# A change to a kernel

A Trainium2 kernel in raw Bass. Each change is traced through the code before it is run; then its result is given, and at the end why.

## The inputs

From the reference program:

~~~python
D_MODEL = 1024
BATCH = 1
SEQ = 512
DEPTH = 1
DEC_BATCH = 8
DEC_SEQ = 1
PAST_LEN = 4096
PAGE_SIZE = 128
MIX_WIDTH = D_MODEL
POOL_WIDTH = MIX_WIDTH // 2
POOL_GROUPS = 4
POOL_GROUP_DIM = POOL_WIDTH // POOL_GROUPS
POOL_WINDOWS = (2, 4, 8, 16)
POOL_BUF = max(POOL_WINDOWS) - 1
MLSTM_WIDTH = MIX_WIDTH - POOL_WIDTH
MLSTM_HEADS = 4
MLSTM_HEAD_DIM = MLSTM_WIDTH // MLSTM_HEADS
MLSTM_CHUNK = 64
N_MEM = 256
CA_HEADS = 4
CA_HEAD_DIM = D_MODEL // CA_HEADS
N_GROUPS = 4
EXPERTS_PER_GROUP = 4
N_EXPERTS = N_GROUPS * EXPERTS_PER_GROUP
TOP_K = 2
D_EXPERT = D_MODEL // 4
ALPHA = (2 * DEPTH) ** 0.25
BETA = (8 * DEPTH) ** -0.25
LN_EPS = 1e-5
GATE_OFF = POOL_WIDTH + 4 * MLSTM_WIDTH
IN_COLS = GATE_OFF + 2 * MLSTM_HEADS
kernel_name = "hymba_pool_mlstm_memxattn_hmoe_step"
F32 = jnp.float32
~~~

The reference program's inputs, by name, type and shape:

~~~text
x_prompt: float32 [1, 512, 1024]
x_sample: float32 [8, 1, 1024]
mem_prompt: float32 [1, 256, 1024]
cache_pool: float32 [1, 8, 15, 512]
state_mlstm_C: float32 [1, 8, 4, 128, 128]
state_mlstm_n: float32 [1, 8, 4, 128]
state_mlstm_m: float32 [1, 8, 4]
cache_mem_k: float32 [1, 8, 256, 4, 256]
cache_mem_v: float32 [1, 8, 256, 4, 256]
emb_ln_g: float32 [1024]
emb_ln_b: float32 [1024]
w_in: float32 [1, 1024, 2568]
b_i: float32 [1, 4]
b_f: float32 [1, 4]
pool_w: float32 [1, 4, 128, 128]
pool_scale: float32 [1, 512]
mlstm_norm_g: float32 [1, 512]
w_out: float32 [1, 1024, 1024]
ln1_g: float32 [1, 1024]
ln1_b: float32 [1, 1024]
ca_wq: float32 [1, 1024, 1024]
ca_wk: float32 [1, 1024, 1024]
ca_wv: float32 [1, 1024, 1024]
ca_wo: float32 [1, 1024, 1024]
ln2_g: float32 [1, 1024]
ln2_b: float32 [1, 1024]
w_gr: float32 [1, 1024, 4]
b_gr: float32 [1, 4]
w_er: float32 [1, 1024, 16]
b_er: float32 [1, 16]
w_gate: float32 [1, 16, 1024, 256]
w_up: float32 [1, 16, 1024, 256]
w_down: float32 [1, 16, 256, 1024]
ln3_g: float32 [1, 1024]
ln3_b: float32 [1, 1024]
~~~

## The kernel

This version passes the check below. Parts that the changes do not touch are left out, as marked.

~~~python
import numpy as np
import concourse.bass as bass
from concourse import mybir
from contextlib import ExitStack
F32 = mybir.dt.float32
BF16 = mybir.dt.bfloat16
U32 = mybir.dt.uint32
I32 = mybir.dt.int32
ALU = mybir.AluOpType
ACT = mybir.ActivationFunctionType
AX = mybir.AxisListType.X
D = 1024
NP_, NS = 512, 8
NTOK = NP_ + NS
TR = 128
# ... lines 16 to 19 left out
NQT = len(PROMPT)
LAST_NORM = [3, 0, 1, 2, 4]
KC = D // 128
H, HD = 4, 128
PW = 512
NPOOL = 15
# ... lines 26 to 32 left out
WR = 3
# ... lines 34 to 60 left out
GRP = [(0, 312), (312, 208)]
# ... lines 62 to 65 left out
PADC = 16
# ... lines 67 to 102 left out
def layer_kernel(nc, a, o):
    (o_xp, o_xs, o_ppool, o_pC, o_pn, o_pm, o_pmk, o_pmv, o_spool, o_sC, o_sn, o_sm) = o
    ctx = ExitStack()
    with ctx:
        def sb(name, shape, dt=F32):
            return ctx.enter_context(nc.sbuf_tensor(name, shape, dt))
        def sem(name):
            return ctx.enter_context(nc.semaphore(name))
# ... lines 111 to 114 left out
        sq2_d = dram("sq2_d", [NS, D])
# ... lines 116 to 123 left out
        wring = sb("wring", [128, WR, KC, 512])
# ... lines 125 to 144 left out
        P = sb("P", [128, 21038])
# ... lines 146 to 150 left out
        ident = con[:, 0:128]
# ... lines 152 to 156 left out
        uT = view(0, 4 * uw, "p (g c) -> p g c", g=4)
# ... lines 158 to 172 left out
        mixT = view(16878, 4160, "p (k c) -> p k c", k=KC)
        memn = view(16878, 2048, "p (m d) -> p m d", m=2)
# ... lines 175 to 224 left out
        gu_slots += [xT.rearrange("p k c -> p (k c)")[:, 0:2 * KC * DE], view(16878, 2 * KC * DE)]
# ... lines 226 to 228 left out
        gu = [x.rearrange("p (g k f) -> p g k f", g=2, k=KC) for x in gu_slots]
        dn = [view(2 * D * n, 2 * D, "p (f d) -> p f d", f=2) for n in range(WR)]
        dn += [mkT.rearrange("p k m -> p (k m)").rearrange("p (f d) -> p f d", f=2), mv[:, :, :]]
        cache = smp[0:NS * NPOOL, 0:512]
        un = smp[:, 0:512]
        qsn, ksn, vsn, n0 = [smp[0:NS, 512 * i:512 * (i + 1)] for i in range(1, 5)]
        qs2 = smp[0:NS, 0:D]
        ctxs = smp[:, 2048:2304]
        cross_rows = smp[0:NS, 1120:1120 + D]
# ... lines 238 to 260 left out
        chosen = smp[0:1, 2462:2462 + NSORT].bitcast(I32)
        eps = sb("eps", [128, 1])
        act_full, act_free, dve_full, dve_free = sem("act_full"), sem("act_free"), sem("dve_full"), sem("dve_free")
# ... lines 264 to 270 stand in the diff
        x3_centred, x3_scaled, last_ready, x_out, half_out = [sem(s) for s in ("x3_centred", "x3_scaled", "last_ready", "x_out", "half_out")]
        var_ready, rstd_ready = sem("var_ready"), sem("rstd_ready")
        out_done, beta_out = sem("out_done"), sem("beta_out")
# ... lines 274 to 291 left out
        sq2_out, kq_done = sem("sq2_out"), sem("kq_done")
# ... lines 293 to 321 left out
        at, used = {}, {}
        def wcols(w, c0, n=512):
            return w[0].rearrange("(k p) c -> p k c", p=128)[:, :, c0:c0 + n]
        BLOCKS = [("wk0", wcols(a["ca_wk"], 0)), ("wk1", wcols(a["ca_wk"], 512)),
# ... lines 326 to 332 left out
        BI = {name: i for i, (name, _) in enumerate(BLOCKS)}
# ... lines 334 to 375 left out
        def add_windows(add, g, link):
            src = uT[:, g]
            for j in range(g + 1):
                d, s = pp[:, j % 2], 1 << j
                ins = add(d[:, PADC:PADC + NP_], src[:, PADC:PADC + NP_], src[:, PADC - s:PADC + NP_ - s], ALU.add)
# ... lines 381 to 385 left out
        def _(pe):
            na, nd = [0], [0]
            def bank_a():
                k = na[0]
                na[0] += 1
# ... lines 391 to 393 left out
            def bank_d():
                k = nd[0]
                nd[0] += 1
                if k >= 3:
                    pe.wait_ge(dve_free, k - 2)
                return RING_D[k % 3]
            mm = nc.tensor.matmul
            def use_block(name):
                i = BI[name]
                pe.wait_ge(blk_in[i % WR], 16 * (i // WR + 1))
                return wring[:, i % WR]
            def contract(out, lhs, rhs, n=KC):
                for k in range(n):
                    last = mm(out, lhs(k), rhs(k), start=(k == 0), stop=(k == n - 1))
                return last
            def project(name, cts, src=xT, groups=GRP):
                w = use_block(name)
                for ct in cts:
                    for c0, cn in groups:
                        bk = bank_a()
                        last = contract(bk[:, 0:cn], lambda k: w[:, k, ct * 128:ct * 128 + 128],
# ... lines 415 to 424 stand in the diff
            def memory_block(name, m, between=None):
                w = wring[:, 0] if name == "wk0" else use_block(name)
                bk = bank_a()
                for k in range(KC):
                    if k == 5 and between:
                        between()
                    if name == "wk0" and m == 0 and k % 2 == 0:
                        if k < 6:
                            pe.wait_ge(wk_in[k // 2], 16)
                        else:
                            use_block(name)
                    last = mm(bk[:, :], memT[:, k, m * 128:m * 128 + 128], w[:, k, :], start=(k == 0), stop=(k == KC - 1))
                last.then_inc(act_full, 1)
                used[BI[name]] = (act_full, na[0])
                at["memory", name, m] = na[0]
            def transpose_cache():
                pe.wait_ge(cache_in, 16)
                bk = bank_d()
                n = NS * NPOOL
                for g in range(4):
                    last = nc.tensor.transpose(bk[:, g * n:g * n + n], cache[:, g * 128:g * 128 + 128], ident[0:n, 0:n])
                last.then_inc(dve_full, 1)
            def transpose_keys(m):
                pe.wait_ge(act_free, at["memory", "wk1", m])
                for q in range(2):
                    bk = bank_a()
                    for k in range(4):
                        last = nc.tensor.transpose(bk[:, k * 128:k * 128 + 128], mkn[:, m, (4 * q + k) * 128:(4 * q + k + 1) * 128], ident)
                    last.then_inc(act_full, 1)
            def transpose_x(t, ready, nth=None):
                pe.wait_ge(ready, t + 1 if nth is None else nth + 1)
                n = rows_of(t)
                for q in range(2):
                    bk = bank_a()
                    for k in range(4):
                        last = nc.tensor.transpose(bk[:, k * n:k * n + n], xn[0:n, t, (4 * q + k) * 128:(4 * q + k + 1) * 128], ident[0:n, 0:n])
                    last.then_inc(act_full, 1)
                at["x2 rows", t] = na[0]
            turn_memory(0, (bank_a(), bank_d()))
            second = (bank_a(), bank_d())
# ... lines 465 to 480 left out
            memory_block("wv1", 1)
            transpose_cache()
            transpose_x(4, x0_ready)
# ... lines 484 to 490 stand in the diff
                    for g in range(4):
                        k = 2 * g + j
                        last = mm(bk[32 * g:32 * g + 32, 0:cn], wg[:, 8 * k:8 * k + 32], xT[:, k, c0:c0 + cn], start=(j == 0), stop=(j == 1))
                last.then_inc(act_full, 1)
            gate_parts = na[0]
            def product(name, p, halves=(0, 1)):
                w, x = factors(name)[p]
                n = parts_width(name, p)
                if p == 1:
                    use_block(name)
# ... lines 501 to 509 left out
                for i in halves:
# ... lines 511 to 513 left out
                    bank = part_bank(name, p, i)
                    for k in range(4):
                        if name in ROWS:
                            last = mm(bank[:, 0:n], x[:, k, 128 * i:128 * i + 128], w[:, k, :], start=(k == 0), stop=(k == 3))
                        else:
                            last = mm(bank[:, 0:n], w[:, k, 128 * i:128 * i + 128], x[:, k, :], start=(k == 0), stop=(k == 3))
                    last.then_inc(part_full, 1)
                used[BI[name]] = (part_full, made[name, 4, 1] + 1)
            pe.wait_ge(dve_free, nd[0])
            product("q", 1)
            pe.wait_ge(act_free, gate_parts)
            for c0, cn in GRP:
                bk = bank_a()
                mm(bk[0:36, 0:cn], con[:, 340:376], parts[:, c0:c0 + cn], start=True, stop=True).then_inc(act_full, 1)
# ... lines 528 to 549 left out
            nc.tensor.transpose(bk[0:NS, 44:48], frow[:, NP_:NTOK], ident[0:4, 0:4]).then_inc(dve_full, 1)
            at["gcol"] = nd[0]
            for src in (qT, kT):
# ... lines 553 to 555 left out
                last.then_inc(dve_full, 1)
            pe.wait_ge(act_free, sample_values)
            bk = bank_d()
            for h in range(H):
                last = nc.tensor.transpose(bk[:, h * NS:h * NS + NS], vsn[:, h * 128:h * 128 + 128], ident[0:NS, 0:NS])
            last.then_inc(dve_full, 1)
            offs = [0]
            for t in range(NQT):
                offs.append(offs[-1] + NP_ - t * TR)
            def scores(h):
                for t in range(NQT):
                    bk = bank_d()
                    mm(bk[:, 0:NP_ - t * TR], kT[:, h, t * TR:t * TR + TR], qT[:, h, t * TR:NP_], start=True, stop=True).then_inc(dve_full, 1)
                    at["scores", h, t] = nd[0]
                bk = bank_d()
                for t in range(NQT):
                    last = nc.tensor.transpose(bk[:, t * 128:t * 128 + 128], kT[:, h, t * TR:t * TR + TR], ident)
                last.then_inc(dve_full, 1)
                at["keys", h] = nd[0]
            def numerators(h):
                for j in range(NQT):
                    pe.wait_ge(sel_done, NQT * h + j + 1)
                    bk = bank_a()
                    for i in range(j + 1):
                        c0 = offs[i] + (j - i) * TR
                        last = mm(bk[:, 0:HD + 1], pst[:, c0:c0 + TR], vn[:, i, h, :], start=(i == 0), stop=(i == j))
                    last.then_inc(act_full, 1)
                at["numerators", h] = na[0]
            def state(h):
                pe.wait_ge(dve_free, at["keys", h])
                bk = bank_d()
                for i in range(NQT):
                    mm(bk[:, 0:HD], vn[:, i, h, 0:HD], kw[:, i, :], start=(i == 0), stop=(i == NQT - 1))
                for i in range(NQT):
                    last = mm(bk[0:1, HD:2 * HD], vn[:, i, h, HD:HD + 1], kw[:, i, :], start=(i == 0), stop=(i == NQT - 1))
                last.then_inc(dve_full, 1)
                at["state", h] = nd[0]
            def transpose_heads(h, bk=None):
                pe.wait_ge(hn_ready, h + 1)
                bk = bk or bank_d()
                for t in range(NQT):
                    last = nc.tensor.transpose(bk[:, t * TR:t * TR + TR], hn[:, h % 2, t, 0:HD], ident)
# ... lines 598 to 604 stand in the diff
                last.then_inc(dve_full, 1)
                at["last u", i] = nd[0]
# ... lines 607 to 643 stand in the diff
                    bk = bank_d()
                    for k in range(KC):
                        if k == KC // 2 and between:
                            between()
                        last = mm(bk[:, :], src[:, k, START[t]:START[t] + TR], w[:, k, :], start=(k == 0), stop=(k == KC - 1))
                    last.then_inc(dve_full, 1)
                    used[BI[name]] = (dve_full, nd[0])
            def rows_samples(names, src):
                ws = [use_block(name) for name in names]
                bk = bank_a()
                for k in range(KC):
                    for g in range(4):
                        last = mm(bk[32 * g:32 * g + NS, 0:256], src[:, k, NP_:NTOK], ws[g // 2][:, k, g % 2 * 256:g % 2 * 256 + 256],
# ... lines 657 to 679 stand in the diff
            bk = bank_d()
            for h in range(H):
                last = nc.tensor.transpose(bk[0:NS, h * 128:h * 128 + 128], cq[:, h, :], ident)
            last.then_inc(dve_full, 1)
            rows_project(2, WO, mixT)
            transpose_x(1, x1_ready)
            pe.wait_ge(samples_dve, HEADS_READY)
            bk = bank_d()
            for h in range(H):
                last = nc.tensor.transpose(bk[:, h * NS:h * NS + NS], vsn[:, h * 128:h * 128 + 128], ident[0:NS, 0:NS])
            last.then_inc(dve_full, 1)
            samples_mixed = nd[0]
            rows_project(4, WO, mixT)
            transpose_x(2, x1_ready)
            pe.wait_ge(dve_free, samples_mixed)
            rows_samples(WO, mixT)
            for name in WO:
                used[BI[name]] = (act_full, na[0])
            pe.wait_ge(act_free, at["x2 rows", 2])
            pe.wait_ge(dve_free, nd[0])
            product("wq0", 1)
            transpose_x(4, x1_ready, 3)
            at["x1 prompt"] = na[0]
# ... lines 703 to 705 left out
            at["x1 turned"] = na[0]
# ... lines 707 to 712 left out
            for q in range(2):
                bk = bank_a()
                for k in range(4):
                    last = nc.tensor.transpose(bk[0:NS, k * 128:k * 128 + 128], qcT[:, 4 * q + k, NP_:NTOK], ident)
# ... lines 717 to 728 left out
            def transpose_probs(n):
# ... lines 730 to 733 left out
                last.then_inc(dve_full, 1)
# ... lines 735 to 758 left out
            def transpose_sample_scores():
# ... lines 760 to 763 left out
                last.then_inc(dve_full, 1)
                at["sample scores"] = nd[0]
            def transpose_sample_probs():
# ... lines 767 to 770 left out
                last.then_inc(dve_full, 1)
# ... lines 772 to 799 left out
            def router_rows(t, bk=None):
# ... lines 801 to 803 left out
                mm(bk[0:n, 0:20], lgT[:, t % 2, 0:n], con[:, 376:396], start=True, stop=True).then_inc(dve_full, 1)
                at.setdefault(("router rows", t), nd[0])
            def count_choices(n):
# ... lines 807 to 810 left out
                last.then_inc(dve_full, 1)
# ... lines 812 to 820 left out
            def count_last():
# ... lines 822 to 827 left out
                last.then_inc(dve_full, 1)
            def pick_tokens():
# ... lines 830 to 835 left out
                last.then_inc(dve_full, 1)
# ... lines 837 to 847 left out
            def spare():
                pe.wait_ge(act_free, na[0] - 2)
# ... lines 850 to 889 left out
            pe.wait_ge(act_free, na[0])
# ... lines 891 to 898 left out
            pe.wait_ge(act_free, na[0])
# ... lines 900 to 913 left out
            pe.wait_ge(dve_free, nd[0])
            pe.wait_ge(act_free, na[0])
# ... lines 916 to 997 left out
            with pe.If(over > 0):
                with pe.Fori(0, NE) as e:
                    pe.wait_ge(ov_w, e * 48 + 48)
                    for c in range(NCH):
                        n = e * NCH + c
                        pe.wait_ge(ov_x, n * 16 + 16)
                        for q in range(2):
                            for j in range(4):
                                kk = 4 * q + j
                                last = nc.tensor.transpose(ps[q][:, j * C:j * C + C], xg[:, 0, kk * 128:kk * 128 + 128], ident)
# ... lines 1008 to 1012 left out
                        for f in range(2):
                            last = nc.tensor.transpose(HT[0][:, f * C:f * C + C], hrow[:, 0, f * 128:f * 128 + 128], ident)
                        last.then_inc(ov_pe, 1)
                        pe.wait_ge(ov_dve, n * 4 + HIDDEN_COPIED)
                        for q in range(2):
                            for f in range(2):
                                last = mm(YB[q][:, :], hT[:, 0, f, :], dn[0][:, f, q * 512:q * 512 + 512], start=(f == 0), stop=(f == 1))
                        last.then_inc(ov_pe, 1)
        @block.sync
        def _(sp):
            def block_load(i):
                if i >= WR:
                    sp.wait_ge(*used[i - WR])
                sp.dma_start(wring[:, i % WR], BLOCKS[i][1]).then_inc(blk_in[i % WR], 16)
# ... lines 1027 to 1034 left out
                s = n % WS
                sp.dma_start(gu[s][:, 0], one_expert(gate_w, e)).then_inc(gu_in[s], 16)
                sp.dma_start(gu[s][:, 1], one_expert(up_w, e)).then_inc(gu_in[s], 16)
            def down_load(e, n):
# ... lines 1039 to 1045 stand in the diff
            block_load(1)
            xp = a["x_prompt"][0]
            for t in PROMPT:
                sp.dma_start(xn[:, t, :], xp[START[t]:START[t] + TR, :]).then_inc(x_in, 16)
            sp.dma_start(xn[0:NS, SAMPLES, :], a["x_sample"][:, 0, :]).then_inc(x_in, 16)
            sp.dma_start(gb[:, 0, :], a["emb_ln_g"].partition_broadcast(128)).then_inc(emb_in, 16)
            sp.dma_start(gb[:, 1, :], a["emb_ln_b"].partition_broadcast(128)).then_inc(emb_in, 16)
            block_load(2)
            sp.dma_start(cache, a["cache_pool"][0].rearrange("b r c -> (b r) c")).then_inc(cache_in, 16)
            for i in range(3, BI["wc0"] + 1):
                block_load(i)
            sp.wait_ge(act_full, at["pool"])
            for n in range(2):
# ... lines 1059 to 1068 stand in the diff
                kv_load(b - 1)
            kv_load(NS - 1)
            kv_load(NS)
            kv_load(NS + 1)
            kv_load(NS + 2)
            sp.wait_ge(*used[NB - WR])
# ... lines 1075 to 1080 left out
            for n in range(1, NFULL):
                sp.wait_ge(*used[NB - WR + n])
# ... lines 1083 to 1113 left out
            with sp.If(over > 0):
# ... lines 1115 to 1137 left out
                for t in range(NT):
                    n = rows_of(t)
                    sp.dma_start(centred3[0:n, t, :], x2_d[START[t]:START[t] + n, :]).then_inc(x_in, 16)
                for i, t in enumerate(LAST_NORM):
# ... lines 1142 to 1159 left out
        def _(act):
# ... lines 1161 to 1166 left out
                act.wait_ge(act_full, k + 1)
                return RING_A[k % 3]
            def link(ins):
# ... lines 1170 to 1176 stand in the diff
            act.dma_start(con[:, 128:COLS], a["consts"][:, 128:COLS]).then_inc(con_in, 16)
            def take_memory(name, hf, m):
                dstn = mkn if name == "k" else mv
# ... lines 1180 to 1218 left out
            act.wait_ge(small_in, 16 * 13)
# ... lines 1220 to 1229 left out
            A(trow[:, 0:NP_], trow[:, 0:NP_], ACT.Exp, scale=-1.0).then_inc(rows_act, 1)
# ... lines 1231 to 1236 left out
            for t in range(NQT):
                offs.append(offs[-1] + NP_ - t * TR)
            def take_projection(dstn, cts, scale, groups=GRP, off=0):
                for ct in cts:
                    for c0, cn in groups:
                        bk = full()
                        A(dstn[:, ct, off + c0:off + c0 + cn], bk[:, 0:cn], ACT.Copy, scale=scale).then_inc(act_free, 1)
            def weights(h):
# ... lines 1245 to 1247 left out
                for t in range(NQT):
                    bias = gcol[:, 4 * t + h:4 * t + h + 1]
                    A(wcol[:, t, h:h + 1], mb[:, NP_ - 1:NP_], ACT.Exp, bias=bias)
                    ins = A(pst[:, offs[t]:offs[t + 1]], mb[:, t * TR:NP_], ACT.Exp, bias=bias)
                    ins.then_inc(wexp_done, 1)
            def take_numerators(h):
                if h >= 2:
                    act.wait_ge(dve_full, at["heads", h - 2])
# ... lines 1256 to 1258 left out
            def take_og(cts):
                for ct in cts:
                    for c0, cn in GRP:
                        bk = full()
                        A(sgT[:, ct, c0:c0 + cn], bk[:, 0:cn], ACT.Exp, scale=-1.0).then_inc(act_free, 1)
# ... lines 1264 to 1266 left out
                link(A(x, x, ACT.Ln, bias=1.0))
                A(x, x, ACT.Exp, scale=-1.0).then_inc(sig_done, 1)
            weights(0)
# ... lines 1270 to 1290 stand in the diff
            def take_sample_rows(dstn):
                bk = full()
                for g in range(4):
# ... lines 1294 to 1304 left out
            for q in range(2):
                bk = full()
                A(qs2[:, q * 512:q * 512 + 512], bk[0:NS, :], ACT.Copy).then_inc(act_free, 1)
# ... lines 1308 to 1331 left out
            def take_router(t):
                n = rows_of(t)
                bk = full()
                if t >= 2:
                    act.wait_ge(dve_full, at["router rows", t - 2])
# ... lines 1337 to 1350 left out
            def turn_x(t):
                n = rows_of(t)
                act.wait_ge(x2_ready, t + 1)
                A(xturn[0:n, t], xn[0:n, t, :].rearrange("p (q k) -> p k q", k=KC), ACT.Copy).then_inc(x2_turned, 1)
# ... lines 1355 to 1432 left out
            for i, t in enumerate(LAST_NORM):
# ... lines 1434 to 1438 left out
                A(r, square3[0:n, t:t + 1], ACT.Sqrt, scale=1.0 / D, bias=eps[0:n, :]).then_inc(x3_root, 1)
# ... lines 1440 to 1445 left out
            act.dma_start(o_xp[0, START[t]:START[t] + TR, 512:D], centred3[:, t, 512:D]).then_inc(half_out, 16)
            with act.If(over > 0):
# ... lines 1448 to 1451 left out
                act.wait_ge(x_in, 80 + 16 * NT)
                for t in range(NT):
                    n = rows_of(t)
                    turned = centred3[0:n, t, :].rearrange("p (k q) -> p k q", k=KC)
                    A(xn[0:n, t, :].rearrange("p (q k) -> p k q", k=KC), turned, ACT.Copy, scale=ALPHA).then_inc(xa_ready, 1)
                for i, t in enumerate(LAST_NORM):
# ... lines 1458 to 1461 left out
                    A(rstd[0:n, t:t + 1], square3[0:n, t:t + 1], ACT.Sqrt, scale=1.0 / D, bias=eps[0:n, :]).then_inc(x3_root, 1)
        @block.vector
        def _(dve):
# ... lines 1465 to 1467 left out
            def full():
                k = nf[0]
                nf[0] += 1
                dve.wait_ge(dve_full, k + 1)
                return RING_D[k % 3]
            def link(ins):
                steps[0] += 1
                ins.then_inc(dve_step, 1)
                dve.wait_ge(dve_step, steps[0])
# ... lines 1477 to 1501 left out
            dve.wait_ge(x_in, 80)
# ... lines 1503 to 1505 left out
            def sum_weights(name, n, after=None):
# ... lines 1507 to 1511 left out
                if n == 1:
                    dve.wait_ge(blk_in[BI[name] % WR], 16 * (BI[name] // WR + 1))
# ... lines 1514 to 1581 left out
                sum_weights("q", n)
            bk = full()
            cT = bk[:, 0:4 * NS * NPOOL].rearrange("p (g b r) -> p g b r", g=4, b=NS)
            for g in range(4):
# ... lines 1586 to 1592 stand in the diff
            for p in STEPS[1:]:
                add_parts("q", p, qT, HD ** -0.5)
                if p in (2, 6, 7, 5):
                    sum_weights("k", {2: 1, 6: 2, 7: 3, 5: 4}[p])
# ... lines 1597 to 1600 left out
            link(V.tensor_tensor_scan(brow[:, 0:NP_], frow[:, 0:NP_], zrow[:, 0:NP_], 0.0, ALU.add, ALU.add))
            link(V.tensor_tensor(irow[:, 0:NP_], irow[:, 0:NP_], brow[:, 0:NP_], ALU.subtract))
            link(V.tensor_tensor_scan(mrow[:, 0:NP_], irow[:, 0:NP_], irow[:, 0:NP_], 0.0, ALU.max, ALU.max))
            link(V.tensor_tensor(trow[:, 0:NP_], brow[:, 0:NP_], mrow[:, 0:NP_], ALU.add))
            V.tensor_copy(colv[0:4, 11:12], trow[:, NP_ - 1:NP_]).then_inc(rows_dve, 1)
            V.tensor_scalar(mrow[:, 0:NP_], mrow[:, 0:NP_], -1.0, None, ALU.mult).then_inc(rows_dve, 1)
# ... lines 1607 to 1633 left out
            def products(h):
                for t in range(NQT):
# ... lines 1636 to 1638 left out
                    V.tensor_tensor(blk, bk[:, 0:NP_ - t * TR], blk, ALU.mult).then_inc(dve_free, 1)
# ... lines 1640 to 1685 left out
            def head_norm2(h):
                dve.wait_ge(hs_rstd, h + 1)
                dve.wait_ge(hs_var, h + 1)
                for t in range(NQT):
                    x = hn[:, h % 2, t, 0:HD]
                    last = V.tensor_scalar(x, x, hagg[:, t, 0:1], den[:, 1, t:t + 1], ALU.subtract, ALU.mult)
                last.then_inc(hn_ready, 1)
            def take_heads(h):
                bk = full()
                dve.wait_ge(sig_done, h // 2 + 1)
                V.scalar_tensor_tensor(mixT[:, 4 + h, 0:NP_], bk[:, :], colv[:, 4 + h:5 + h], sgT[:, h, 0:NP_], ALU.mult, ALU.mult).then_inc(dve_free, 1)
            def carried(b):
                dve.wait_ge(c_in[BUF[b]], 32 * (earlier(b) + 1))
                for h in range(H):
                    last = V.tensor_tensor_reduce(out=Cq_b[BUF[b]][:, h, :], in0=Cs[BUF[b]][:, h, :], in1=Cq_b[BUF[b]][:, h, :], scale=1.0, scalar=0.0,
                                                  op0=ALU.mult, op1=ALU.add, accum_out=cq[:, h, b:b + 1])
                last.then_inc(cq_done, 1)
            def take_last(i):
                bk = full()
                V.tensor_copy(un[0:NPOOL + NS, 256 * i:256 * i + 256], bk[0:NPOOL + NS, 0:256]).then_inc(dve_free, 1)
            def pool_diff(g):
                w = 2 << g
# ... lines 1708 to 1714 stand in the diff
                us = uT[:, g, PADC + NP_:PADC + NTOK]
                link(V.tensor_tensor(s[:, 0:16], s[:, 0:16], invc[:, g, :], ALU.mult))
                V.scalar_tensor_tensor(u[:, 16:], s[:, 16:], 1.0 / w, u[:, 16:], ALU.mult, ALU.subtract)
                V.tensor_tensor(u[:, 0:16], s[:, 0:16], u[:, 0:16], ALU.subtract)
                link(V.tensor_tensor(csum[:, g, :], csum[:, g, :], us, ALU.add))
# ... lines 1720 to 1755 stand in the diff
                V.tensor_copy(rt[0:n, t, 0:20], bk[0:n, 0:20]).then_inc(dve_free, 1)
            def residual(t, signal, between=(), meanwhile=None):
                for q in range(2):
# ... lines 1759 to 1773 left out
            dve.wait_ge(gb_in, 32)
            residual(0, x1_ready)
            carried(7)
# ... lines 1777 to 1873 left out
            def choose(n):
                rows, r, one = routing(n)
                gmax, m1, m2, acc, first = one["gmax"], one["m1"], one["m2"], one["acc"], one["first"]
                g, e16, gx, og, o1, o2, ein = [r[:, lo:hi] for lo, hi in ((0, 4), (4, 20), (20, 24), (24, 28), (28, 32), (32, 36), (36, 40))]
# ... lines 1878 to 1926 left out
            dve.wait_ge(gb_in, 64)
# ... lines 1928 to 1947 left out
            def choose_last():
# ... lines 1949 to 1952 left out
                g, gx, og, o1, o2, ein = [r[:, :, lo:hi] for lo, hi in ((0, 4), (20, 24), (24, 28), (28, 32), (32, 36), (36, 40))]
# ... lines 1954 to 2058 left out
            def expert_out(p):
# ... lines 2060 to 2063 left out
                V.tensor_scalar(ysb[:, p % 3, 512:D], ps[5][:, :], entry(p)[:, 1:2], None, ALU.mult).then_inc(y_dve, 1)
# ... lines 2065 to 2089 left out
            dve.wait_ge(gb_in, 96)
# ... lines 2091 to 2100 left out
            for i, t in enumerate(LAST_NORM):
# ... lines 2102 to 2121 left out
                V.tensor_scalar(mean3[0:n, t:t + 1], part3[0:n, t, 0:1], part3[0:n, t, 1:2], -1.0 / D, ALU.add, ALU.mult).then_inc(x3_mean, 1)
# ... lines 2123 to 2130 left out
            with dve.If(over > 0):
                for i in range(3):
                    dve.wait_ge(y_out[i], 16 * SCATTERS[i])
                with dve.Fori(0, NE * NCH) as n:
# ... lines 2135 to 2149 left out
                    V.tensor_scalar(ysb[:, 0, 512:D], ps[5][:, :], list1[:, 1:2], None, ALU.mult).then_inc(ov_dve, 1)
                    dve.wait_ge(ov_out, n * 16 + 16)
                for i, t in enumerate(LAST_NORM):
# ... lines 2153 to 2157 left out
                    V.tensor_scalar(mean3[0:n, t:t + 1], part3[0:n, t, 0:1], -1.0 / D, None, ALU.mult).then_inc(x3_mean, 1)
# ... lines 2159 to 2166 left out
        def _(pool):
            G = nc.gpsimd
            steps = [0]
            def link(ins):
# ... lines 2171 to 2176 stand in the diff
            G.memset(wr[:, 20 * KC:], 0.0)
            G.memset(colv[:, 10:11], 0.0)
            link(G.memset(wg[:, 8 * KC:], 0.0))
            col = lambda ap: ap.rearrange("(c one) -> c one", one=1)
            pool.dma_start(colv[0:4, 8:9], col(a["b_i"][0])).then_inc(small_in, 16)
            pool.dma_start(colv[32:36, 9:10], col(a["b_f"][0])).then_inc(small_in, 16)
            pool.dma_start(colv[0:4, 10:11], col(a["b_gr"][0])).then_inc(small_in, 16)
            pool.dma_start(colv[4:20, 10:11], col(a["b_er"][0])).then_inc(small_in, 16)
            for g in range(4):
                pool.dma_start(colv[:, g:g + 1], col(a["pool_scale"][0, g * 128:g * 128 + 128])).then_inc(small_in, 16)
                pool.dma_start(colv[:, 4 + g:5 + g], col(a["mlstm_norm_g"][0, g * 128:g * 128 + 128])).then_inc(small_in, 16)
# ... lines 2188 to 2190 left out
            def norm_rstd(t):
# ... lines 2192 to 2195 left out
                link(G.tensor_scalar(x, agg[0:n, 1:2], LN_EPS, None, ALU.add))
                G.tensor_tensor(x, x, half[0:n, 0:1], ALU.pow).then_inc(rstd_ready, 1)
# ... lines 2198 to 2200 left out
            pool.dma_start(wg[:, 0:8 * KC].rearrange("p (k c) -> p k c", k=KC), win[:, :, GO:GO + 8]).then_inc(wgr_in, 16)
            wr_k = wr[:, 0:20 * KC].rearrange("p (k c) -> p k c", k=KC)
            pool.dma_start(wr_k[:, :, 0:4], a["w_gr"][0].rearrange("(k p) c -> p k c", p=128)).then_inc(wgr_in, 16)
            pool.dma_start(wr_k[:, :, 4:20], a["w_er"][0].rearrange("(k p) c -> p k c", p=128)).then_inc(wgr_in, 16)
            pool.dma_start(poolw[:, :, :], a["pool_w"][0].rearrange("g c e -> c g e")).then_inc(small_in, 16)
            for t in range(1, NT):
                norm_rstd(t)
            G.memset(tokz[:, :, :, 1:2], 0.0)
            for w in (0, 2):
                G.iota(tokz[:, :, :, w].bitcast(I32), pattern=[[0, R // 128], [0, NE]], base=NOROW, channel_multiplier=0).then_inc(memset_done, 1)
            pool.wait_ge(memset_done, 2)
            pool.dma_start(lst_d.rearrange("(p r) w -> p (r w)", p=128), tokz.bitcast(U32).rearrange("p j e w -> p (j e w)")).then_inc(lst_zero, 16)
            def masks(h):
# ... lines 2214 to 2216 left out
                for t in range(NQT):
                    pool.wait_ge(dve_free, at["scores", h, t])
                    blk = pst[:, offs[t]:offs[t] + TR]
                    G.affine_select(blk, blk, pattern=[[1, TR]], compare_op=ALU.is_ge, fill=0.0, base=0, channel_multiplier=-1).then_inc(sel_done, 1)
            def head_rstd(h, n, m):
                pool.wait_ge(hs_var, h + 1)
                link(G.tensor_scalar(den[0:n, 1, 0:m], hagg[0:n, 0:m, 1:2].rearrange("p t c -> p (t c)"), LN_EPS, None, ALU.add))
                G.tensor_tensor(den[0:n, 1, 0:m], den[0:n, 1, 0:m], half[0:n, 0:m], ALU.pow).then_inc(hs_rstd, 1)
# ... lines 2225 to 2234 left out
            def update_state(b):
# ... lines 2236 to 2239 left out
                G.tensor_tensor(c, c, wv, ALU.mult)
                link(G.tensor_tensor(k, k, vv, ALU.mult))
                G.tensor_tensor(c, c, k, ALU.add).then_inc(cupd_done, 1)
                pool.wait_ge(cupd_done, b + 1)
                pool.dma_start(o_sC[0, b].rearrange("h v k -> v h k"), c).then_inc(c_store[BUF[b]], 16)
            def window_sums():
                pool.wait_ge(act_free, at["u", 0])
                G.tensor_tensor(sums0, uT[:, 0, PADC:PADC + NP_], uT[:, 0, PADC - 1:PADC + NP_ - 1], ALU.add).then_inc(usum_done, 1)
            link(G.memset(zeros, 0.0))
            pool.wait_ge(blk_in[BI["v"] % WR], 16 * (BI["v"] // WR + 1))
# ... lines 2250 to 2256 left out
            pool.dma_start(mask_d, mrow[:, 0:NP_]).then_inc(mask_out, 16)
# ... lines 2258 to 2260 left out
            pool.wait_ge(*used[BI["k"]])
            G.memset(vn[:, :, :, HD:HD + 1], 1.0).then_inc(memset_done, 1)
            pool.wait_ge(*used[BI["v"]])
            G.memset(uT[:, :, 0:PADC], 0.0).then_inc(memset_done, 1)
            G.memset(pp[:, :, 0:PADC], 0.0).then_inc(memset_done, 1)
# ... lines 2266 to 2268 left out
            pool.dma_start(qk_d[:, 512:1024], ksn).then_inc(bounce, 16)
            pool.dma_start(swc_d, sg8[:, 16:20]).then_inc(bounce, 16)
            pool.dma_start(o_sn[0].rearrange("b h k -> b (h k)"), n0).then_inc(sn_out, 16)
# ... lines 2272 to 2298 stand in the diff
                pool.dma_start(gb[:, 0, :], a[gname][0].partition_broadcast(128)).then_inc(gb_in, 16)
                pool.dma_start(gb[:, 1, :], a[bname][0].partition_broadcast(128)).then_inc(gb_in, 16)
            for i in range(2):
                pool.wait_ge(c_out[i], 64)
            norm_vectors("ln1_g", "ln1_b")
            load_state(7)
            pool.wait_ge(dve_free, at["last u", 0])
            pool.dma_start(o_ppool[0, 0], un[0:NPOOL, :]).then_inc(un_out, 16)
            pool.dma_start(o_spool[0, :, NPOOL - 1, :], un[NPOOL:NPOOL + NS, :]).then_inc(un_out, 16)
            pool.dma_start(o_spool[0, :, 0:NPOOL - 1, :], a["cache_pool"][0, :, 1:NPOOL, :]).then_inc(un_out, 16)
            norm_rstd(0)
            update_state(7)
            norm_rstd(1)
            head_rstd(4, NS, H)
            for t in (2, 4, SAMPLES):
                norm_rstd(t)
            pool.wait_ge(x1_ready, NT)
# ... lines 2316 to 2323 stand in the diff
                x = kvr[:, b % 3]
                G.tensor_tensor(x, x, qb[:, b % 4:b % 4 + 1].broadcast_to([128, 2, D]), ALU.mult).then_inc(kq_done, 1)
            pool.wait_ge(sq2_out, 16)
            pool.wait_ge(dve_free, at["probs", 4 * NQT - 1])
            G.memset(paz, 0.0).then_inc(tok_ready, 1)
            for w, second in ((0, 0), (2, NTOK)):
                G.iota(tokg[:, 0:SAMPLES, :, w].bitcast(I32), pattern=[[TR, SAMPLES], [second, 2]], base=0, channel_multiplier=1).then_inc(tok_ready, 1)
                for t in (SAMPLES, 4):
                    G.iota(tokg[:, t, :, w].bitcast(I32), pattern=[[second, 2]], base=START[t], channel_multiplier=1).then_inc(tok_ready, 1)
            pool.wait_ge(tok_ready, 7)
            def gather(p):
# ... lines 2335 to 2339 left out
                pool.indirect_dma_start(out=xg[:, s, :], out_offset=None, in_=x2_d, bounds_check=NTOK - 1, oob_is_err=False,
# ... lines 2341 to 2365 left out
            def scatter(p):
                pool.wait_ge(y_act, p + 1)
                pool.wait_ge(y_dve, p + 1)
                pool.indirect_dma_start(out=y_d, out_offset=bass.IndirectOffsetOnAxis(ap=entry(p)[:, 2:3].bitcast(U32), axis=0),
                                        in_=ysb[:, p % 3, :], in_offset=None, bounds_check=2 * NTOK - 1, oob_is_err=False).then_inc(y_out[p % 3], 16)
# ... lines 2371 to 2417 left out
            with pool.If(over > 0):
# ... lines 2419 to 2422 left out
                def step(i, done):
                    G.tensor_tensor(turn[:, i:i + 1], turn[:, 3:4], turn[:, 3:4], ALU.mult).then_inc(done, 1)
# ... lines 2425 to 2427 left out
                with pool.Fori(0, NE * NCH) as n:
# ... lines 2429 to 2434 left out
                    pool.indirect_dma_start(out=y_d, out_offset=bass.IndirectOffsetOnAxis(ap=list1[:, 2:3].bitcast(U32), axis=0),
                                            in_=ysb[:, 0, :], in_offset=None, bounds_check=2 * NTOK - 1, oob_is_err=False).then_inc(ov_out, 16)
# ... lines 2437 to 2454 left out
~~~

## The check

Each version is built for the chip and then run in the instruction-level simulator with its race detector on. The run must end, and the outputs must be finite and agree with the reference within bounds. A version can fail by a data race, a semaphore race, a deadlock, NaN or inf, wrong values, a read of memory that it has not written, or a refusal by the build. The simulator fills memory that was never written with NaN and refuses most reads of bytes that still belong to an earlier tile.

## Change 1, to the kernel above

~~~diff
--- before.py
+++ after.py
@@ -264,7 +264,8 @@
         dve_step, act_step, pool_step = sem("dve_step"), sem("act_step"), sem("pool_step")
         mem_in = [sem(f"mem_in{m}") for m in range(2)]
         wk_in = [sem(f"wk_in{q}") for q in range(3)]
-        ident_in, con_in, x_in, gb_in, small_in, cache_in = [sem(s) for s in ("ident_in", "con_in", "x_in", "gb_in", "small_in", "cache_in")]
+        HALF_MEMORY, CONSTANTS = 16, 32
+        ident_ready, con_in, x_in, gb_in, small_in, cache_in = [sem(s) for s in ("ident_ready", "con_in", "x_in", "gb_in", "small_in", "cache_in")]
         wgr_in, st_in, emb_in = sem("wgr_in"), sem("st_in"), sem("emb_in")
         blk_in = [sem(f"blk_in{i}") for i in range(WR)]
         x0_ready, x1_ready, x2_ready, rows_out = sem("x0_ready"), sem("x1_ready"), sem("x2_ready"), sem("rows_out")
@@ -415,10 +416,12 @@
                                         lambda k: src[:, k, c0:c0 + cn])
                         last.then_inc(act_full, 1)
                 used[BI[name]] = (act_full, na[0])
-            pe.wait_ge(ident_in, 16)
+            pe.wait_ge(ident_ready, 1)
             def turn_memory(m, banks):
                 pe.wait_ge(mem_in[m], 16)
                 for q in range(2):
+                    if (m, q) == (0, 1):
+                        pe.wait_ge(con_in, HALF_MEMORY)
                     for k in range(4):
                         last = nc.tensor.transpose(banks[q][:, k * 128:k * 128 + 128], memn[:, m, (4 * q + k) * 128:(4 * q + k + 1) * 128], ident)
                     last.then_inc(act_full if q == 0 else dve_full, 1)
@@ -484,7 +487,7 @@
             at["x0 turned"] = na[0]
             pe.wait_ge(act_free, na[0])
             pe.wait_ge(wgr_in, 48)
-            pe.wait_ge(con_in, 16)
+            pe.wait_ge(con_in, CONSTANTS)
             for c0, cn in GRP:
                 bk = bank_a()
                 for j in range(2):
@@ -598,7 +601,7 @@
                 last.then_inc(dve_full, 1)
                 at.setdefault(("heads", h), nd[0])
             def transpose_last(i):
-                pe.wait_ge(act_free, at["u", i])
+                pe.wait_ge(act_free, at["u", 2 * i + 1])
                 bk = bank_d()
                 for g in range(2):
                     last = nc.tensor.transpose(bk[0:NPOOL + NS, g * 128:g * 128 + 128], uT[:, 2 * i + g, PADC + NP_ - NPOOL:PADC + NTOK], ident)
@@ -607,37 +610,43 @@
             pe.wait_ge(memset_done, 5)
             pe.wait_ge(*taken["v", 4, 1])
             scores(0)
-            project("og", (0, 1))
-            at["og", 0] = na[0]
+            project("og", (0,))
             numerators(0)
             state(0)
+            project("og", (1,))
             scores(1)
-            project("og", (2, 3))
-            at["og", 1] = na[0]
+            project("og", (2,))
             transpose_heads(0)
             numerators(1)
             state(1)
+            project("og", (3,))
             scores(2)
-            project("u", (2, 3))
-            at["u", 1] = na[0]
+            def project_u(g):
+                project("u", (g,))
+                at["u", g] = na[0]
+            project_u(2)
             transpose_heads(1)
-            transpose_last(1)
             numerators(2)
             state(2)
+            project_u(3)
             scores(3)
-            project("u", (0, 1))
-            at["u", 0] = na[0]
+            project_u(0)
             transpose_heads(2)
             at["heads", 2] = nd[0]
-            transpose_last(0)
+            transpose_last(1)
             numerators(3)
             state(3)
-            for i, g in enumerate((2, 3, 1, 0)):
+            project_u(1)
+            transpose_heads(3)
+            at["heads", 3] = nd[0]
+            def pool_product(i, g):
                 pe.wait_ge(dif_done, i + 1)
                 for c0, cn in GRP:
                     bk = bank_a()
                     mm(bk[:, 0:cn], poolw[:, g, :], uT[:, g, PADC + c0:PADC + c0 + cn], start=True, stop=True).then_inc(act_full, 1)
-            at["pool"] = na[0]
+            for i, g in enumerate((2, 3, 0)):
+                pool_product(i, g)
+            transpose_last(0)
             def rows_project(t, names, src, between=None):
                 for name in names:
                     w = use_block(name)
@@ -657,23 +666,24 @@
                                   start=(k == 0), stop=(k == KC - 1))
                 last.then_inc(act_full, 1)
             WO = ("wo0", "wo1")
+            def wo_steps(bank, name, ks):
+                w = wring[:, BI[name] % WR]
+                for k in ks:
+                    if k == 7:
+                        pe.wait_ge(dve_free, at["heads", 3])
+                    last = mm(bank[:, :], mixT[:, k, 0:TR], w[:, k, :], start=(k == 4), stop=(k == 1))
+                return last
             pe.wait_ge(dve_free, at["heads", 2])
-            head_bank = bank_d()
-            at["heads", 3] = nd[0]
-            banks = []
             for name in WO:
-                banks.append(bank_d())
-                w = use_block(name)
-                for k in (4, 5, 6, 2, 3, 1, 0):
-                    if k == 2:
-                        pe.wait_ge(act_free, na[0])
-                    mm(banks[-1][0:TR, :], mixT[:, k, 0:TR], w[:, k, :], start=(k == 4), stop=False)
-                if name == "wo0":
-                    transpose_heads(3, head_bank)
-            pe.wait_ge(dve_free, at["heads", 3])
-            for name, bk in zip(WO, banks):
-                w = wring[:, BI[name] % WR]
-                mm(bk[0:TR, :], mixT[:, KC - 1, 0:TR], w[:, KC - 1, :], start=False, stop=True).then_inc(dve_full, 1)
+                use_block(name)
+            wo_banks = [bank_d() for name in WO]
+            wo_steps(wo_banks[0], "wo0", (4, 5, 6, 7))
+            pool_product(3, 1)
+            at["pool"] = na[0]
+            wo_steps(wo_banks[1], "wo1", (4, 5, 6, 7))
+            pe.wait_ge(act_free, at["pool"])
+            for name, bank in zip(WO, wo_banks):
+                wo_steps(bank, name, (2, 3, 0, 1)).then_inc(dve_full, 1)
             rows_project(1, WO, mixT)
             transpose_x(0, x1_ready)
             pe.wait_ge(cq_done, NS)
@@ -1039,7 +1049,7 @@
                 sp.dma_start(dn[n % WS], one_expert(down_w, e)).then_inc(dn_in[n % WS], 16)
             def memory_load(m):
                 sp.dma_start(memn[:, m, :], a["mem_prompt"][0, m * 128:m * 128 + 128, :]).then_inc(mem_in[m], 16)
-            memory_load(0)
+            sp.dma_start(memn[:, 0, 0:512], a["mem_prompt"][0, 0:128, 0:512]).then_inc(mem_in[0], 16)
             for q in range(4):
                 sp.dma_start(wring[:, 0, 2 * q:2 * q + 2, :], BLOCKS[0][1][:, 2 * q:2 * q + 2, :]).then_inc(wk_in[q] if q < 3 else blk_in[0], 16)
             memory_load(1)
@@ -1059,10 +1069,10 @@
                 kv_load(n)
             sp.wait_ge(part_full, made["wq1", 3, 1] + 1)
             kv_load(2)
-            block_load(BI["wc1"])
             sp.wait_ge(sq2_out, 16)
             for b in range(4):
                 sp.dma_start(qb[:, b % 4], sq2_d[b].partition_broadcast(128)).then_inc(qb_in[b % 4], 16)
+            block_load(BI["wc1"])
             for b in range(4, NS):
                 sp.wait_ge(kq_done, b - 3)
                 sp.dma_start(qb[:, b % 4], sq2_d[b].partition_broadcast(128)).then_inc(qb_in[b % 4], 16)
@@ -1170,7 +1180,7 @@
                 steps[0] += 1
                 ins.then_inc(act_step, 1)
                 act.wait_ge(act_step, steps[0])
-            act.dma_start(ident, a["consts"][:, 0:128]).then_inc(ident_in, 16)
+            act.dma_start(memn[:, 0, 512:D], a["mem_prompt"][0, 0:128, 512:D]).then_inc(con_in, 16)
             for m in range(2):
                 bk = full()
                 A(memT[:, 0:4, m * 128:m * 128 + 128], bk[:, :].rearrange("p (k c) -> p k c", k=4), ACT.Copy).then_inc(act_free, 1)
@@ -1270,21 +1280,25 @@
             act.wait_ge(samples_dve, GATES_DIFFER)
             A(sg8[:, 12:20], sg8[:, 12:20], ACT.Exp)
             A(sg8[:, 20:24], sg8[:, 8:12], ACT.Exp, scale=-1.0).then_inc(samples_act, 1)
-            take_og((0, 1))
+            take_og((0,))
             take_numerators(0)
             weights(1)
+            take_og((1,))
             finish_og((0, 1))
-            take_og((2, 3))
+            take_og((2,))
             take_numerators(1)
             weights(2)
+            take_og((3,))
             finish_og((2, 3))
-            take_projection(uT, (2, 3), 1.0, off=PADC)
+            take_projection(uT, (2,), 1.0, off=PADC)
             take_numerators(2)
             weights(3)
-            take_projection(uT, (0, 1), 1.0, off=PADC)
+            take_projection(uT, (3,), 1.0, off=PADC)
+            take_projection(uT, (0,), 1.0, off=PADC)
             take_numerators(3)
+            take_projection(uT, (1,), 1.0, off=PADC)
             act.wait_ge(c_store[0], 16 * BUF.count(0))
-            for g in (2, 3, 1, 0):
+            for g in (2, 3, 0, 1):
                 for c0, cn in GRP:
                     bk = full()
                     A(mixT[:, g, c0:c0 + cn], bk[:, 0:cn], ACT.Copy, scale=colv[:, g:g + 1]).then_inc(act_free, 1)
@@ -1586,7 +1600,7 @@
                 w = 2 << g
                 last = V.tensor_reduce(csum[:, g, :], cT[:, g, :, NPOOL - (w - 1):NPOOL], AX, ALU.add)
             last.then_inc(dve_free, 1)
-            dve.wait_ge(con_in, 16)
+            dve.wait_ge(con_in, CONSTANTS)
             V.tensor_copy(trib[:, :], con[:, 128:128 + TR])
             dve.wait_ge(act_free, at["x0 turned"])
             sum_tokens("q", (0, WIDE), 0, True)
@@ -1708,7 +1722,7 @@
                 if g == 0:
                     dve.wait_ge(usum_done, 1)
                 else:
-                    dve.wait_ge(act_free, at["u", g // 2])
+                    dve.wait_ge(act_free, at["u", g])
                     link(add_windows(V.tensor_tensor, g, link))
                 s = pp[:, g % 2, PADC:PADC + NP_] if g > 0 else sums0
                 u = uT[:, g, PADC:PADC + NP_]
@@ -1720,36 +1734,36 @@
                 V.scalar_tensor_tensor(us, csum[:, g, :], 1.0 / w, us, ALU.mult, ALU.subtract).then_inc(dif_done, 1)
             head_norm1(0)
             take_state(0)
+            head_norm2(0)
             products(1)
             carried(0)
             carried(1)
-            head_norm2(0)
             take_heads(0)
             head_norm1(1)
             take_state(1)
+            head_norm2(1)
             products(2)
             carried(2)
             carried(3)
-            head_norm2(1)
             take_heads(1)
-            take_last(1)
             head_norm1(2)
             take_state(2)
+            pool_diff(2)
+            head_norm2(2)
             products(3)
-            head_norm2(2)
-            pool_diff(2)
             carried(4)
+            carried(5)
             pool_diff(3)
-            carried(5)
             take_heads(2)
-            take_last(0)
-            pool_diff(1)
+            take_last(1)
             pool_diff(0)
             head_norm1(3)
             take_state(3)
             head_norm2(3)
+            take_heads(3)
+            pool_diff(1)
+            take_last(0)
             carried(6)
-            take_heads(3)
             def take_logits(t):
                 bk = full()
                 n = rows_of(t)
@@ -2171,6 +2185,9 @@
                 steps[0] += 1
                 ins.then_inc(pool_step, 1)
                 pool.wait_ge(pool_step, steps[0])
+            link(G.memset(ident, 1.0))
+            link(G.affine_select(ident, ident, pattern=[[1, 128]], compare_op=ALU.is_ge, fill=0.0, base=0, channel_multiplier=-1))
+            G.affine_select(ident, ident, pattern=[[-1, 128]], compare_op=ALU.is_ge, fill=0.0, base=0, channel_multiplier=1).then_inc(ident_ready, 1)
             link(G.memset(half[:, :], -0.5))
             G.memset(eps[:, :], LN_EPS)
             G.memset(onesb[:, :], 1.0)
@@ -2272,27 +2289,27 @@
             pool.dma_start(o_sm[0], sg8[:, 8:12]).then_inc(out_done, 16)
             pool.wait_ge(bounce, 48)
             pool.dma_start(wcb[:, :, :].rearrange("p b h -> p (b h)"), swc_d.rearrange("b h -> (b h)").partition_broadcast(128)).then_inc(bounce, 16)
+            head_rstd(0, TR, NQT)
             pool.wait_ge(bounce, 64)
             pool.wait_ge(lst_zero, 16)
             pool.wait_ge(zero_out, 16)
             load_state(0)
             load_state(1)
-            head_rstd(0, TR, NQT)
             masks(1)
             for h in (0, 1):
                 update_state(2 * h)
                 update_state(2 * h + 1)
+                head_rstd(h + 1, TR, NQT)
                 load_state(2 * h + 2)
                 load_state(2 * h + 3)
                 state_out(h)
-                head_rstd(h + 1, TR, NQT)
                 masks(h + 2)
             state_out(2)
             update_state(4)
+            window_sums()
             update_state(5)
-            window_sums()
+            head_rstd(3, TR, NQT)
             load_state(6)
-            head_rstd(3, TR, NQT)
             state_out(3)
             update_state(6)
             def norm_vectors(gname, bname):
@@ -2316,8 +2333,8 @@
             norm_vectors("ln2_g", "ln2_b")
             pool.wait_ge(act_free, at["sample q"])
             pool.wait_ge(sn_out, 16)
+            pool.dma_start(sq2_d, qs2).then_inc(sq2_out, 16)
             pool.dma_start(sortc, a["consts"][:, SORT0:SORT0 + SORTC]).then_inc(sortc_in, 16)
-            pool.dma_start(sq2_d, qs2).then_inc(sq2_out, 16)
             for b in range(NS):
                 pool.wait_ge(kv_in[b % 3], 16 * (b // 3 + 1))
                 pool.wait_ge(qb_in[b % 4], 16 * (b // 4 + 1))
~~~

### Trace

1. Hunks in order.
 - Semaphores: `ident_in` becomes `ident_ready`; `HALF_MEMORY, CONSTANTS = 16, 32` on `con_in`.
 - PE start: waits `ident_ready` 1, and `con_in` 16 before q=1 of `turn_memory(0)`; later `con_in` 32.
 - `transpose_last(i)` waits `at["u", 2*i+1]`.
 - PE middle: `og` and `u` projected one column tile at a time; `transpose_last` and the pool products move.
 - `wo` for tile 0: two banks, k order 4,5,6,7 then 2,3,0,1.
 - SP: half of `memn[:, 0]`; `wc1` load after the first four `qb` loads.
 - ACT: loads the other half of `memn`; takes reordered.
 - DVE: `con_in` 32; `pool_diff(g)` waits `at["u", g]`; `head_norm2`, `pool_diff`, `take_last`, `carried(6)` move.
 - Pool: builds `ident`; moves `head_rstd`, `window_sums`, and the `sq2_d` store.

2. Identity. `memset(ident, 1.0)`, then a select with pattern `[[1, 128]]` and multiplier -1 keeps column >= partition; the second keeps partition >= column. Only the diagonal stays 1. The first two are linked through `pool_step`, and the third raises `ident_ready`. The PE waits for 1 before its first transpose. The remaining constants DMA covers `con[:, 128:COLS]`, disjoint from it. Closed.

3. `con_in` now counts two DMAs. Can parts of both make up the 16? The Trainium skill, in its DMA page, warns that two DMAs in flight on one semaphore allow exactly that. The constants DMA is issued by ACT after the loop `for m in range(2)`, whose second `full()` waits `act_full` 2. That increment comes from PE work behind `turn_memory(0)` q=1, hence behind the PE wait for 16. The second DMA therefore starts only after the wait has passed. The threshold of 32 needs both. Data: q=0 reads columns 0 to 511, guarded by `mem_in[0]`; q=1 reads 512 to 1023, guarded by `con_in`. Sound.

4. Ring A order. PE: og0, num0, og1, og2, num1, og3, u2, num2, u3, u0, num3, u1, pool 2, 3, 0, 1. ACT takes og0, num0, og1, og2, num1, og3, u2, num2, u3, u0, num3, u1, then g in (2, 3, 0, 1). They match. `used[BI["og"]]` is overwritten by each call and ends at og3, so the block is released after its last reader.

5. Ring D order. PE: state 0, scores 1, heads 0, state 1, scores 2, heads 1, state 2, scores 3, heads 2, last 1, state 3, heads 3, last 0, wo banks. DVE: `take_state(0)`, `products(1)`, `take_heads(0)`, ..., `products(3)`, `take_heads(2)`, `take_last(1)`, `take_state(3)`, `take_heads(3)`, `take_last(0)`. They match too.

6. What does `transpose_last` read, and who writes it? It reads `uT[:, 2 * i + g, PADC + NP_ - NPOOL:PADC + NTOK]`, the last 15 prompt columns and the 8 sample columns. `take_last` copies the result to `un`, which is stored as `o_ppool[0, 0]` and the last row of `o_spool`. `pool_diff(g)` writes the same columns in place: `V.scalar_tensor_tensor(u[:, 16:], s[:, 16:], 1.0 / w, u[:, 16:], ...)` with `u = uT[:, g, PADC:PADC + NP_]`, and the last instruction writes `us`. Before the change, `take_last(1)` stood before `pool_diff(2)` and `pool_diff(3)`, and `take_last(0)` before `pool_diff(1)` and `pool_diff(0)`. The `full()` inside `take_last` made the DVE wait until the PE had read the raw columns.

7. New DVE order: `pool_diff(2)`, `head_norm2(2)`, `products(3)`, `carried(4)`, `carried(5)`, `pool_diff(3)`, `take_heads(2)`, `take_last(1)`. Is there another edge holding `pool_diff(3)` behind `transpose_last(1)`? Its wait is `act_free` at `at["u", 3]`, an ACT count for a projection before `scores(3)`. `products(3)` waits on scores 3, which the PE issues before `project_u(0)` and before the transpose. No PE signal later than the transpose has been seen. In the other direction, is the transpose ahead of or behind the write through the PE's waits? It waits `act_free` for u3, `hn_ready` 3 (from `head_norm2(2)`, before `pool_diff(3)`), and its `bank_d` requires the third bank back, the last score bank of head 3, freed by `products(3)`, also before `pool_diff(3)`. Nothing orders the DVE's write of `uT[:, 3]` tail columns against the PE's read. That is a read and a write of the same SBUF bytes on two engines without order.

8. Group 2 is worse in another way: `transpose_heads(2)` waits `hn_ready` 3, raised after `pool_diff(2)`, so the transpose of group 2 follows the overwrite on every schedule and `un` gets differences instead of u. For i=0, `pool_product(2, 0)` waits `dif_done` 3 before `transpose_last(0)`, so group 0 is overwritten as well; group 1 (`pool_diff(1)` after `take_heads(3)`, with the transpose issued after heads 3) is unordered like group 3.

9. Remaining places. `wo`: each bank starts at k=4 and stops at k=1, k=7 waits for `at["heads", 3]`, and k 0 to 3 wait for `at["pool"]`; the two groups are in separate banks. KV loads wait `act_full` at `at["pool"]`, behind `transpose_last(0)` on the PE, which completes matmuls in order. `window_sums` waits u0, independent of `update_state(5)`. `carried(6)` now follows `take_last(0)`, while ACT waits `c_store[0]` for `16 * BUF.count(0)` before taking pool banks. If `BUF[6]` were 0, a cycle through ring A's banks could form; the line defining `BUF` is left out, so nothing rests on it.

10. Forecast: the ordering of `take_last` before `pool_diff` is lost. Two consequences follow, unordered accesses on groups 3 and 1, and certain wrong pool-buffer values on groups 2 and 0. The values would be compared only after the run, while the race detector meets `uT[:, 3]` during it. A data race is expected first.

Verdict before the run: it fails with a data race (chance of passing: 4 in 100).

### Result

The version failed with a data race.

~~~text
RaceCondition: Single-core race (core 0)
WRITE(P) without proper synchronization with prior op READ(P) which is PE instruction #592, but this WRITE is only synchronized with PE instructions through #570.
Prior Instruction I-845 :  PE Matmult out=[dt.float32@ps3_set+128:[[512, 23], [1, 128]]] in=[dt.float32@con_set:[[534, 128], [1, 128]], dt.float32@P_set+2121:[[21038, 128], [1, 23]]] start_tensor_calc=True stop_tensor_calc=True is_transpose=True tile_size=(128, 32) tile_position=(0, 0)  update:S[dve_full]++1
Current Instruction I-4543 : DVE TensorScalarPtr wait:S[dve_step]>=57 out=[dt.float32@P_set+1640:[[21038, 128], [1, 496]]] in=[dt.float32@P_set+13044:[[21038, 128], [1, 496]], 0.0625, dt.float32@P_set+1640:[[21038, 128], [1, 496]]] op0=AluOpType.mult reverse0=False op1=AluOpType.subtract reverse1=False apply_transpose=False is_tensor_scalar_addr=False is_scalar_tensor_tensor=True is_tensor_tensor_scan=False negate_second_output=False 
~~~

## Trying a fix

Steps 6 to 8 found this. The READ, I-845 at `P_set+2121`, is `transpose_last(1)` on group 3; the WRITE, I-4543, covers 1640 to 2135 in `pool_diff(3)`. Each `take_last` must precede both its groups' differences, with `transpose_last(0)` ahead of the pool products.

~~~diff
--- before.py
+++ after.py
@@ -640,4 +640,5 @@
             transpose_heads(3)
             at["heads", 3] = nd[0]
+            transpose_last(0)
             def pool_product(i, g):
                 pe.wait_ge(dif_done, i + 1)
@@ -647,5 +648,4 @@
             for i, g in enumerate((2, 3, 0)):
                 pool_product(i, g)
-            transpose_last(0)
             def rows_project(t, names, src, between=None):
                 for name in names:
@@ -1749,19 +1749,19 @@
             head_norm1(2)
             take_state(2)
-            pool_diff(2)
             head_norm2(2)
             products(3)
             carried(4)
             carried(5)
-            pool_diff(3)
             take_heads(2)
             take_last(1)
-            pool_diff(0)
+            pool_diff(2)
+            pool_diff(3)
             head_norm1(3)
             take_state(3)
             head_norm2(3)
             take_heads(3)
+            take_last(0)
+            pool_diff(0)
             pool_diff(1)
-            take_last(0)
             carried(6)
             def take_logits(t):
~~~

Each `take_last` waits for its transpose through `full()`, so all four groups are overwritten only after the raw read. Ring D stays heads 2, last 1, state 3, heads 3, last 0 on both sides, and `dif_done` still counts groups 2, 3, 0, 1. `carried(6)` no longer needs any pool product, so no cycle through `c_store[0]` arises there. The remaining risk is a later fault that the race hid, such as the earlier `window_sums` or the moved `wc1` load. Chance of passing: 80 in 100.

The patched version passed the check.

The pass confirms that the raw tails of all four groups are read before the differences overwrite them; the patched version was not run on a chip. It cures the fault. The cause's "with `transpose_last(0)` ahead of the pool products" asks too much for the raw reads: only `pool_product(2, 0)` and `pool_product(3, 1)` wait for differences that follow `take_last(0)`. Whether the first two products could also stand ahead of `transpose_last(0)` without a lock turns on `BUF`, whose line is left out. The patch gives up the early `pool_diff(2)` and `pool_diff(0)`, which now wait for a pair of groups. The moved `wc1` load was not tested alone.

## Why change 1 failed

The rule comes from the code: `pool_diff(g)` rewrites `uT[:, g]` in place, so the raw tail must be read first. Before the change `take_last`, through `full()`, made DVE wait for that PE read ahead of the overwrite.

A chip is harmed too. The Trainium skill's architecture overview says engines synchronise only through semaphores and unsynced access is a real hazard. Moreover, groups 2 and 0 are overwritten before their transposes on every schedule.

The trace in hindsight. Steps 6 and 7 decided it and hold: `take_last` had held DVE behind the raw read, and no other edge protected group 3. Step 8's claims for groups 2 and 0 follow from `hn_ready` and `dif_done`, but no run reached a value check of them. Step 9's doubt about `BUF[6]` was left open. In the patched version `transpose_last(0)` comes before every pool product, so `carried(6)` does not depend on ACT passing `c_store[0]`; the pass therefore does not show whether the changed order would have locked.

To carry over. When in-place updates and deferred copies of the same buffer are reordered across engines, check for each group that some wait still orders the raw read before the overwrite, be it the copy's own wait or another.
